# A change to a kernel

A Trainium2 kernel in Tile. Each change is traced through the code before it is run; then its result is given, and at the end why.

## The inputs

From the reference program:

~~~python
D_MODEL = 1024
BATCH = 1
SEQ = 512
DEPTH = 1
HEAD_DIM = 64
N_HEADS_FOX = 8
N_HEADS_DIL = 8
D_FOX = N_HEADS_FOX * HEAD_DIM
D_DIL = N_HEADS_DIL * HEAD_DIM
D_MIX = D_FOX + D_DIL
D_PROJ = 3 * D_FOX + 3 * D_DIL + N_HEADS_FOX
DIL_PATTERNS = ((128, 1), (512, 4), (2048, 16))
BLOCK = 128
ROPE_THETA = 10000.0
N_GROUPS = 4
EXPERTS_PER_GROUP = 8
N_EXPERTS = N_GROUPS * EXPERTS_PER_GROUP
TOP_K_INNER = 2
D_EXPERT = 512
EPS = 1e-6
NEG = -1e30
FORGET_BIAS_INIT = 3.0
kernel_name = "hymba_fox_dilated_hmoe_block"
_drawn_inputs = setup_inputs
def setup_inputs(seed: int = 0) -> dict:
    key = jax.random.key(seed)
    ks = jax.random.split(key, 20)
    f32 = jnp.float32
    def nrm(k, shape, scale):
        return jax.random.normal(k, shape, f32) * scale
    def gain(k, shape):
        return 1.0 + 0.02 * jax.random.normal(k, shape, f32)
    return {
        "x": jax.random.normal(ks[0], (BATCH, SEQ, D_MODEL), f32),
        "norm_mix": gain(ks[1], (DEPTH, D_MODEL)),
        "w_in": nrm(ks[2], (DEPTH, D_MODEL, D_PROJ), D_MODEL ** -0.5),
        "b_forget": FORGET_BIAS_INIT + 0.1 * jax.random.normal(ks[3], (DEPTH, N_HEADS_FOX), f32),
        "q_norm_fox": gain(ks[4], (DEPTH, HEAD_DIM)),
        "k_norm_fox": gain(ks[5], (DEPTH, HEAD_DIM)),
        "q_norm_dil": gain(ks[6], (DEPTH, HEAD_DIM)),
        "k_norm_dil": gain(ks[7], (DEPTH, HEAD_DIM)),
        "out_norm_fox": gain(ks[8], (DEPTH, D_FOX)),
        "out_norm_dil": gain(ks[9], (DEPTH, D_DIL)),
        "w_out": nrm(ks[10], (DEPTH, D_MIX, D_MODEL), D_MIX ** -0.5),
        "norm_ffn": gain(ks[11], (DEPTH, D_MODEL)),
        "w_router_group": nrm(ks[12], (DEPTH, D_MODEL, N_GROUPS), D_MODEL ** -0.5),
        "b_router_group": nrm(ks[13], (DEPTH, N_GROUPS), 0.01),
        "w_router_expert": nrm(ks[14], (DEPTH, N_GROUPS, D_MODEL, EXPERTS_PER_GROUP), D_MODEL ** -0.5),
        "b_router_expert": nrm(ks[15], (DEPTH, N_GROUPS, EXPERTS_PER_GROUP), 0.01),
        "w_gate": nrm(ks[16], (DEPTH, N_EXPERTS, D_MODEL, D_EXPERT), D_MODEL ** -0.5),
        "w_up": nrm(ks[17], (DEPTH, N_EXPERTS, D_MODEL, D_EXPERT), D_MODEL ** -0.5),
        "w_down": nrm(ks[18], (DEPTH, N_EXPERTS, D_EXPERT, D_MODEL), D_EXPERT ** -0.5),
    }
def setup_inputs(seed=0):
    import zlib
    import numpy as np
    out = dict(_drawn_inputs(seed))
    spreads = {}
    factors = {'q_norm_fox': 10.724,
     'k_norm_fox': 3.373,
     'q_norm_dil': 3.165,
     'k_norm_dil': 3.597,
     'out_norm_dil': 9.021,
     'b_router_group': 29.127,
     'b_router_expert': 25.109,
     'out_norm_fox': 7.506,
     'norm_ffn': 5.72}
    for name, (base, spread) in spreads.items():
        noise = np.random.default_rng([zlib.crc32(name.encode()), seed]).standard_normal(out[name].shape)
        drawn = base * np.exp(spread * noise) if base else spread * noise
        out[name] = __import__('jax').numpy.asarray(drawn.astype(out[name].dtype))
    for name, factor in factors.items():
        out[name] = (out[name] * factor).astype(out[name].dtype)
    return out
~~~

## The kernel

This version passes the check below. Parts that the changes do not touch are left out, as marked.

~~~python
import math
from contextlib import ExitStack
import numpy as np
import concourse.bass as bass
import concourse.tile as tile
from concourse import mybir
from concourse.masks import make_identity
F32 = mybir.dt.float32
F32R = mybir.dt.float32r
BF16 = mybir.dt.bfloat16
FP16 = mybir.dt.float16
I32 = mybir.dt.int32
AF = mybir.ActivationFunctionType
OP = mybir.AluOpType
AX = mybir.AxisListType
PSUM = bass.MemoryType.PSUM
EPS = 1e-6
BIG = 1e30
SEQ = (4, 5, 6, 7, 0, 1, 2, 3)
FIRST = SEQ[0]
K_SMALL = 84
K_GAIN = 256
K_TAB = 1664
PRM = dict(
# ... lines 25 to 36 left out
    g=[5, 10, 7, 12, 6, 1, 1],
    warm=[1, 9, 16],
    xr=[3, 4, 0],
    lw=[96, 109, 111, 111, 119, 116, 133, 137],
# ... lines 41 to 46 left out
def block(ctx, tc, A, out):
    nc = tc.nc
    v, act, pool, pe = nc.vector, nc.scalar, nc.gpsimd, nc.tensor
    ctx.enter_context(tc.manual_schedule())
    def spool(name, side, bufs=1):
        return tc.tile_pool(name=name, bufs=bufs, side=side, reuse_waits="tile")
# ... lines 53 to 57 left out
    pj = ctx.enter_context(tc.tile_pool(name="pj", bufs=2, space=PSUM))
    psS = ctx.enter_context(tc.tile_pool(name="psS", bufs=2, space=PSUM))
    psT = ctx.enter_context(tc.tile_pool(name="psT", bufs=2, space=PSUM))
    psO = ctx.enter_context(tc.tile_pool(name="psO", bufs=1, space=PSUM))
    psM = ctx.enter_context(tc.tile_pool(name="psM", bufs=1, space=PSUM))
    def pt_tile():
        return psT.tile([128, 4, 128], F32, name="pt")
    def warm(n):
        t = pt_tile()
        for j in range(n):
            pe.transpose(t[:, j % 4, :], ident, ident)
    ident = cp.tile([128, 128], F32, name="ident")
    make_identity(nc, ident)
    ks = cp.tile([128, K_SMALL], F32, name="ks")
# ... lines 72 to 75 left out
    mhalf = cp.tile([128, 16], F32, name="mhalf")
    pool.memset(mhalf, -0.5)
    ones1 = cp.tile([128, 1], F32, name="ones1")
    pool.memset(ones1, 1.0)
    hx = cp.tile([128, 4, 1024], F32, name="hx")
    xr = A["x"][0].rearrange("(i p) d -> p i d", p=128)
    xT = A["xt"].rearrange("(k p) t -> p k t", p=128)
    dmask = ap.tile([128, 512], F32, name="dmask", tag="bias1", bufs=1)
    cmask = ap.tile([128, 128], F32, name="cmask", bufs=1)
    ut = ap.tile([128, 512], F32, name="ut", tag="z", bufs=6)
    rope_t = ap.tile([128, 2, 2, 4, 64], F32, name="rope_t", tag="bias3", bufs=1)
    def bcast(a, n=128):
        return bass.AP(tensor=a.tensor, offset=a.offset, ap=[[0, n]] + list(a.ap))
    X = {}
    wsx = wp.tile([128, 768], F32R, name="wsx")
    wsb = wp.tile([128, 2048], F32R, name="wsb")
    wsa = wp.tile([128, 4096], F32R, name="wsa")
    wsu = wp.tile([128, 4096], F32R, name="wsu")
    wr = ex.tile([128, 4096], F32, name="wr")
    state = dict(raw=0, w=4)
    def raw_piece(j, n):
        return wr[:, 2 * n * j:2 * n * j + 2 * n].rearrange("p (a c) -> p a c", a=2)
    def split_piece(p, j):
        n = ncol(p)
        at = SPLIT_AT[state["w"] % 6 if p != FIRST else 6 + j]
        return [t[:, a:a + 2 * n].rearrange("p (a c) -> p a c", a=2) for t, a in at]
    SPLIT_AT = [((wsu, 0), (wsu, 768)), ((wsu, 1536), (wsu, 2304)), ((wsa, 0), (wsa, 768)), ((wsa, 1536), (wsa, 2304)),
                ((wsb, 0), (wsb, 768)), ((wsx, 0), (wsa, 3072)),
                ((wsa, 3312), (wsa, 2528)), ((wsa, 1744), (wsu, 0)), ((wsu, 784), (wsu, 1568)), ((wsu, 2352), (wsu, 3136))]
    W = {}
    def ncol(p):
        return 392 if p == FIRST else 384
    def load_w(p, parts=(0, 1, 2, 3), cut=(0, 2)):
        n = ncol(p)
        s = SEQ.index(p)
        c = 3072 * s + (64 if s else 0)
        w = W.setdefault(p, {})
        for j in parts:
            w[j] = raw_piece(state["raw"] % 4, n)
            state["raw"] += 1
            src = A["wq"][:, c + 2 * n * j:c + 2 * n * j + 2 * n].rearrange("p (a c) -> p a c", a=2)
            for lo, hi in zip(cut, cut[1:]):
                nc.sync.dma_start(w[j][:, lo:hi], src[:, lo:hi])
                yield
    def split_w(p, j, a=0, b=2):
        if a == 0:
            RW[p, j] = W[p][j]
            W[p][j] = split_piece(p, j)
            state["w"] += 1
        raw, (hi, lo) = RW[p, j], W[p][j]
        act.activation(hi[:, a:b], raw[:, a:b], AF.Copy)
        v.tensor_sub(lo[:, a:b], raw[:, a:b], hi[:, a:b])
    RW = {}
    ms = cp.tile([128, 4], F32, name="ms")
    r_x = cp.tile([128, 4], F32, name="r_x")
    epsr = cp.tile([128, 4], F32, name="epsr")
    kg = cp.tile([128, 1], F32, name="kg")
    XR = {}
    def load_xt(j):
        if j < 3:
            XR[j] = ap.tile([128, 2, 512], F32, name="xraw", tag=("PT0", "PT1", "bias3")[j], bufs=1)
        else:
            XR[j] = qkb[:, 1].rearrange("p (a b) d -> p a (b d)", a=2)
        cut = (0, 1, 2) if j == 0 else (0, 2)
        for lo, hi in zip(cut, cut[1:]):
            nc.sync.dma_start(XR[j][:, lo:hi], xT[:, 2 * j + lo:2 * j + hi, :])
            yield
    def split_x(j, cs=(0, 1)):
        if not X:
            X["h"] = ex.tile([128, 8, 512], F32R, name="xh")
            X["l"] = ex.tile([128, 8, 512], F32R, name="xl")
        xh, xl = X["h"], X["l"]
        for c in cs:
            k = 2 * j + c
            g = colv[:, k:k + 1]
            act.activation(xh[:, k, :], XR[j][:, c, :], AF.Copy, scale=g)
            v.scalar_tensor_tensor(xl[:, k, :], XR[j][:, c, :], g, xh[:, k, :], op0=OP.mult, op1=OP.subtract)
    def x_stat(i):
        scr = ap.tile([128, 1024], F32, name="scr", tag=("PT0", "PT1")[i % 2], bufs=1)
        act.activation(scr, hx[:, i, :], AF.Square, scale=1.0 / 32.0, accum_out=ms[:, i:i + 1])
    def x_rstd():
        pool.tensor_scalar(epsr, ms, EPS, None, op0=OP.add)
        pool.tensor_tensor(r_x, epsr, mhalf[:, 0:4], op=OP.pow)
        pool.tensor_scalar(epsr, epsr, EPS, None, op0=OP.mult)
    def load_rope():
        r = []
        for s in range(2):
            cs = ap.tile([128, 512], F32, name="cs", tag="z", bufs=6)
            nc.sync.dma_start(cs[:, :256], A["kt"][:, 256 * s:256 * s + 256])
            r.append(cs)
        gt = ap.tile([128, 512], F32, name="gains", tag="z", bufs=6)
        nc.sync.dma_start(gt[:, :K_GAIN], A["gains"])
        return r + [gt[:, :K_GAIN].rearrange("p (a s d) -> p a s d", a=2, s=2)]
    def prep_rope(r):
        for s in range(2):
            for a in range(2):
                pool.tensor_mul(rope_t[:, a, s], r[s][:, :256].rearrange("p (i d) -> p i d", d=64),
                                r[2][:, a, s].unsqueeze(1).to_broadcast([128, 4, 64]))
        for s in range(2):
            pool.tensor_scalar(rope_t[:, 1, s], rope_t[:, 1, s], -0.125, None, op0=OP.mult)
    def load_tabs():
        nc.sync.dma_start(dmask, A["kt"][:, 512:1024])
        nc.sync.dma_start(cmask, A["kt"][:, 1024:1152])
        nc.sync.dma_start(ut, A["kt"][:, 1152:1664])
    qkb = ex.tile([128, 2, 4, 256], F32, name="qkb")
    qks = ex.tile([128, 4, 512], F32R, name="qks")
    PJ, QK, V, QT, EB = {}, {}, {}, {}, []
    slot_x = ex.tile([128, 4096], F32, name="slotx")
    fz = cp.tile([128, 4, 8], F32, name="fz")
    def ip_mm(p, i, ks_):
        n = ncol(p)
        xh, xl = X["h"], X["l"]
        ps = PJ[p, i]
        t = slice(128 * i, 128 * i + 128)
        for k in ks_:
            wh, wl = (w[:, k % 2] for w in W[p][k // 2])
            pe.matmul(ps[:, :n], xh[:, k, t], wh, start=(k == 0), stop=False)
            pe.matmul(ps[:, :n], xh[:, k, t], wl, start=False, stop=False)
            pe.matmul(ps[:, :n], xl[:, k, t], wh, start=False, stop=(k == 7))
    def ip_half(p, i, half, mid):
        if half == 0 and (p, i) not in PJ:
            PJ[p, i] = pj.tile([128, 512], F32, name="pjt")
        ip_mm(p, i, range(4 * half, 4 * half + 2))
        mid()
        ip_mm(p, i, range(4 * half + 2, 4 * half + 4))
        if half == 1:
            ip_evac(p, i)
        elif EB:
            EB.pop()()
    def ip_evac(p, i):
        ps = PJ.pop((p, i))
        if i == 0:
            QK[p] = qkb[:, p % 2]
            V[p] = ap.tile([128, 4, 128], F32, name="v", bufs=3)
        sq = ap.tile([128, 256], F32, name="sq", bufs=1)
        ss = ap.tile([128, 8], F32, name="ss", bufs=4)
# ... lines 212 to 219 left out
    def ip_evac2(p, i, ps, ss):
# ... lines 221 to 225 left out
        nn = ap.tile([128, 4, 64], F32, name="nn", tag="bias0")
        ms_ = [ap.tile([128, 4, 64], F32, name="m1", tag="bias2", bufs=1), ap.tile([128, 4, 64], F32, name="m1v", bufs=1)]
# ... lines 228 to 253 left out
    cscr = nc.dram_tensor("c_scratch", (8, 512), F32).ap()
    lf = cp.tile([128, 4, 8], F32, name="lf")
    def forget():
        a, e, s, s2 = (ap.tile([128, 32], F32, name=f"f{n}", bufs=1) for n in "aest")
# ... lines 258 to 260 left out
        act.activation(e, a, AF.Exp, scale=-1.0)
# ... lines 262 to 277 left out
    def forget2():
        p = psM.tile([128, 512], F32, name="pm")
        for j in range(4):
            pe.matmul(p[:8, 128 * j:512], lf[:, j, :], ut[:, :512 - 128 * j], start=(j == 0), stop=(j == 3))
        csb = ap.tile([8, 512], F32, name="csb", tag="z", bufs=6)
        v.tensor_copy(csb, p[:8, :])
        nc.sync.dma_start(cscr, csb)
    BI = {}
    def bias_load(p, i):
        n = 128 * (i + 1)
        b = ap.tile([128, 2, n], F32, name=f"bias{i}", bufs=(2, 1, 1, 1)[i])
        BI[p, i] = b
        nc.sync.dma_start(b, bcast(cscr[2 * p:2 * p + 2, :n]))
        pool.tensor_add(b[:, :, n - 128:n], b[:, :, n - 128:n], cmask.unsqueeze(1).to_broadcast([128, 2, 128]))
    Z, PT, SQ = {}, {}, {}
    rg = cp.tile([128, 2, 4], F32, name="rg")
    MH, ML = {}, {}
    for p in range(8):
        if p == 0:
            mhl = [ex.tile([128, 2, 4, 2, 128], F32R, name=f"mhl0{c}") for c in "ab"]
        elif p == 4:
            mhl = [ex.tile([128, 4, 4, 2, 128], F32R, name="mhl1")]
        MH[p], ML[p] = ([t[:, :, p % 4, j] for t in mhl] for j in range(2))
    def s_mm(p, i):
        n = 128 * (i + 1)
        qh, ql, kh, kl = QT[p]
        pss = [psS.tile([128, 512], F32, name="ps_s") for _ in range(2)]
# ... lines 305 to 309 left out
        sm = ap.tile([128, 3, 2], F32, name="sm", bufs=6)
        for h in range(2):
            z = ap.tile([128, 512], F32, name="z", bufs=6)
# ... lines 313 to 318 left out
    def norm(p, i):
        n = 128 * (i + 1)
        sm = Z[p, i, 0][1]
        v.reciprocal(sm[:, 2, :], sm[:, 1, :])
        for h in range(2):
            z = Z[p, i, h][0]
            v.tensor_scalar(z[:, :n], z[:, :n], sm[:, 2, h:h + 1], None, op0=OP.mult)
    def p_tr(p, i):
        if i == 0:
            PT[p] = [ap.tile([128, 4, 512], F32, name=f"PT{h}", bufs=1) for h in range(2)]
        for h in range(2):
            t = pt_tile()
            z = Z.pop((p, i, h))[0]
            for j in range(i + 1):
                pe.transpose(t[:, j, :], z[:, 128 * j:128 * j + 128], ident)
            v.tensor_copy(PT[p][h][:, :i + 1, 128 * i:128 * i + 128], t[:, :i + 1, :])
    def pv(p):
        o = psO.tile([128, 512], F32, name="po")
# ... lines 337 to 343 left out
        for j, (hi, lo) in enumerate(zip(MH[p], ML[p])):
# ... lines 345 to 347 left out
        if p % 4 == 0:
            SQ[p // 4] = ap.tile([128, 512], F32, name="osum", bufs=1)
            act.activation(SQ[p // 4], o, AF.Square)
        else:
            sq = ap.tile([128, 512], F32, name="osq", tag="z", bufs=6)
            act.activation(sq, o, AF.Square)
            pool.tensor_add(SQ[p // 4], SQ[p // 4], sq)
    def ssq_mm(p):
        if p % 4 < 3:
            return
        g = p // 4
        sq = SQ.pop(g)
        m = psM.tile([128, 512], F32, name="pm")
        for i in range(4):
            pe.matmul(m[:, i:i + 1], sq[:, 128 * i:128 * i + 128], ones1, start=True, stop=True)
        v.tensor_scalar(rg[:, g], m[:, :4], 1.0 / 512.0, EPS, op0=OP.mult, op1=OP.add)
        pool.tensor_tensor(rg[:, g], rg[:, g], mhalf[:, 0:4], op=OP.pow)
    WO = {}
    w_out = A["w_out"][0].rearrange("(k p) d -> p k d", p=128)
    OPS = [(1, 0), (1, 1), (0, 0), (0, 1)]
    ORAW = ((3072, 3584, 0, 512), (1024, 1536, 2048, 2560))
    OUTS = [[(t, at + 1024 * k, at + 1024 * k + 512) for k, (t, at) in enumerate(x)]
            for x in ([(wsu, 0)] * 4, [(wsa, 0)] * 4, [(wsb, 0)] * 2 + [(wsu, 0)] * 2, [(wsa, 0)] * 4)]
    def load_wo(s, k):
        g, n = OPS[s]
        at = ORAW[s % 2][k]
        nc.sync.dma_start(wr[:, at:at + 1024].rearrange("p (k d) -> p k d", k=2),
                       w_out[:, 4 * g + k:4 * g + k + 2, 512 * n:512 * n + 512])
    def split_wo(s, k):
        i, (t, h, l) = ORAW[s % 2][k], OUTS[s][k]
        raw, hi, lo = wr[:, i:i + 512], t[:, h:h + 512], t[:, l:l + 512]
        act.activation(hi, raw, AF.Copy)
        v.tensor_sub(lo, raw, hi)
        WO[s, k] = (hi, lo)
    def op_mm(s, i, mid={}):
        g, n = OPS[s]
        ps = pj.tile([128, 512], F32, name="pjt")
        for k in range(4):
            for f in mid.get(k, ()):
                f()
            wh, wl = WO[s, k]
            p = 4 * g + k
            j, t = (i // 2, i % 2) if g == 0 else (0, i)
            pe.matmul(ps, MH[p][j][:, t], wh, start=(k == 0), stop=False)
            pe.matmul(ps, MH[p][j][:, t], wl, start=False, stop=False)
            pe.matmul(ps, ML[p][j][:, t], wh, start=False, stop=(k == 3))
        return s, i, ps
    def op_ev(s, i, ps, cut=(0, 512)):
        g, n = OPS[s]
        for lo, hi in zip(cut, cut[1:]):
            ns = slice(512 * n + lo, 512 * n + hi)
            v.scalar_tensor_tensor(hx[:, i, ns], ps[:, lo:hi], rg[:, g, i:i + 1], hx[:, i, ns], op0=OP.mult, op1=OP.add)
    at = {}
    LAG = PRM["lag"]
    def put(h, f, *a, front=False):
        x = at.setdefault(h, [])
        x.insert(0 if front else len(x), (f, a))
    def do(h):
        for f, a in at.pop(h, []):
            f(*a)
# ... lines 408 to 427 left out
    def part_of(w, c):
        return w[0][c % 2].rearrange("(h p k) f -> h p (k f)", h=2, p=128)[c // 2]
    def load_part(t, h, w, c):
        nc.sync.dma_start(t[:, 2048 * h:2048 * h + 2048], part_of(A[w], c))
    put(113, lambda: [load_part(slot_x, h, "w_gate", h) for h in range(2)])
    def load_x():
        for n, w in (("h", (("w_gate", 3), ("w_up", 0))), ("l", (("w_up", 1), ("w_up", 2)))):
            n = "x" + n
            X[n] = ex.tile([128, 4096], F32, name="slot" + n, tag=n)
            for h in range(2):
                load_part(X[n], h, *w[h])
    def load_q(n, w, c):
        X[n] = ex.tile([128, 2048], F32, name="slot" + n, tag=n)
        load_part(X[n], 0, w, c)
# ... lines 442 to 457 left out
    CS = load_rope()
    for i in range(4):
        nc.sync.dma_start(hx[:, i, :], xr[:, i, :])
    for i in range(4):
        PJ[FIRST, i] = (pj if i < 2 else psS).tile([128, 512], F32, name="pjt" if i < 2 else "ps_s")
# ... lines 463 to 476 left out
    PJ[SEQ[1], 0] = psO.tile([128, 512], F32, name="po")
    PJ[SEQ[1], 1] = psM.tile([128, 512], F32, name="pm")
# ... lines 479 to 497 left out
    UNITS = [(0, 0), (0, 1), (0, 2), (0, 3), (1, 0), (1, 1), (1, 2), (1, 3),
             (2, 0), (2, 1), (3, 0), (2, 2), (3, 1), (2, 3), (3, 2), (3, 3)]
    pend = []
# ... lines 501 to 513 left out
def moe(ctx, tc, A, out, G):
    nc = tc.nc
    v, act, pool, pe = nc.vector, nc.scalar, nc.gpsimd, nc.tensor
    hx, ident, mhalf, bcast, spool, pt_tile, warm, colv, colx, rb = (
        G[k] for k in ("hx", "ident", "mhalf", "bcast", "spool", "pt_tile", "warm", "colv", "colx", "rb"))
    pj, psS, psT, psO, psM, split_wo, OPS = (G[k] for k in ("pj", "psS", "psT", "psO", "psM", "split_wo", "OPS"))
    out = out[0]
    NS = 22
    NP = 16
    GONE = 1000
    G["st_ap"].close()
    me = ctx.enter_context(spool("me", "left"))
    wg, wu, wd = A["w_gate"][0], A["w_up"][0], A["w_down"][0]
    state = dict(n=0)
    MO = [(q, u) for q in range(NP) for u in range(3)]
    AT = {x: m for m, x in enumerate(MO)}
    CUT = [0] + PRM["cut"] + [1024]
    def place(m, c):
        n = 4 * m + c
        return units[n % NS]
    def src(m, c):
        q, u = MO[m]
        return (wg, wu, wd)[u][2 * q + c % 2].rearrange("(h p k) f -> h p (k f)", h=2, p=128)[c // 2]
    def rows(q, u, e, k):
        f, n = (1024, 2) if u == 2 else (512, 4)
        return place(AT[q, u], 2 * (k // n) + e)[:, f * (k % n):f * (k % n) + f]
    def load():
        m, c = divmod(state["n"], 4)
        state["n"] += 1
        if m < 3 * NP - 1:
            nc.sync.dma_start(place(m, c), src(m, c))
        elif m < 3 * NP and c == 3:
            for lo, hi in zip(CUT, CUT[1:]):
                for k in range(4):
                    nc.sync.dma_start(*(t.rearrange("p (k f) -> p k f", k=2)[:, :, lo:hi] for t in (place(m, k), src(m, k))))
    wrt = me.tile([128, 8, 36], F32, name="wrt")
    nc.sync.dma_start(wrt, A["wrt"].rearrange("p (k e) -> p k e", e=36))
    pool.tensor_mul(wrt, wrt, colv[:, 8:16].unsqueeze(2).to_broadcast([128, 8, 36]))
    IMP = dict(allow_small_or_imprecise_dtypes=True)
    io = me.tile([128, 128], F32, name="io")
    pool.iota(io, pattern=[[1, 128]], base=1, channel_multiplier=0, **IMP)
    offs = me.tile([128, 4], F32, name="offs")
    pool.iota(offs, pattern=[[-128, 4]], base=GONE + 1, channel_multiplier=0, **IMP)
    rev = me.tile([128, 32], F32, name="rev")
    pool.iota(rev, pattern=[[-1, 32]], base=32, channel_multiplier=0, **IMP)
    pidx = me.tile([128, 1], F32, name="pidx")
    pool.iota(pidx, pattern=[[0, 1]], base=0, channel_multiplier=1, **IMP)
    slt = me.tile([128, 128], BF16, name="slt")
    pool.tensor_scalar(slt, io, pidx, None, op0=OP.is_gt)
    one = me.tile([128, 128], BF16, name="one")
    pool.memset(one, 1.0)
    zero = me.tile([128, 128], BF16, name="zero")
    pool.memset(zero, 0.0)
    sl = ctx.enter_context(spool("sl", "left"))
    xg = sl.tile([128, 1024], F32, name="xg")
    pool.memset(xg, 0.0)
    spare = sl.tile([128, 2048], F32, name="slots")
    hd = nc.dram_tensor("h_scratch", (512, 1024), F32).ap()
    lslots = [sl.tile([128, 4096], F32, name=f"slot{j}") for j in range(1)]
    L = me.tile([128, 4, 36], F32, name="L")
    ms2 = me.tile([128, 4, 4], F32, name="ms2")
    def route_half(i, n):
        sq = ms2[:, i]
        scr = me.tile([128, 512], F32, name="scr", tag="sg")
        for c in range(1 + n):
            m = 512 // (1 + n)
            at = 512 * n + m * c
            act.activation(scr[:, m * c:m * c + m], hx[:, i, at:at + m], AF.Square, scale=1.0 / 32.0,
                           accum_out=sq[:, n + c:n + c + 1])
        t = pt_tile()
        for k in range(4):
            pe.transpose(t[:, k, :], hx[:, i, 512 * n + 128 * k:512 * n + 128 * k + 128], ident)
        if n:
            pool.tensor_tensor(sq[:, 0:1], sq[:, 0:1], sq[:, 1:2], op=OP.add)
            pool.tensor_scalar(sq[:, 2:3], sq[:, 2:3], sq[:, 0:1], EPS, op0=OP.add, op1=OP.add)
            pool.tensor_tensor(sq[:, 3:4], sq[:, 2:3], mhalf[:, 0:1], op=OP.pow)
            nc.sync.dma_start(hd[128 * i:128 * i + 128], hx[:, i, :])
        hT = me.tile([128, 4, 128], F32, name="hT", tag=("yh", "yl")[n])
        act.activation(hT, t, AF.Copy)
        return hT
    def route_logit(i, n, hT):
        pl = psM.tile([128, 512], F32, name="pm")
        for k in range(4):
            pe.matmul(pl[:, :36], hT[:, k, :], wrt[:, 4 * n + k, :], start=(k == 0), stop=(k == 3))
        if n == 0:
            v.tensor_copy(L[:, i, :], pl[:, :36])
            return
        r = ms2[:, i, 3:4]
        v.scalar_tensor_tensor(L[:, i, :], L[:, i, :], r, rb, op0=OP.mult, op1=OP.add)
        v.scalar_tensor_tensor(L[:, i, :], pl[:, :36], r, L[:, i, :], op0=OP.mult, op1=OP.add)
    def tmp(n, *shape, dt=F32, tag=None):
        return me.tile([128] + list(shape), dt, name=n, tag=tag or n)
    def bc(a, *shape):
        return a.to_broadcast([128] + list(shape))
    mg, fp = tmp("mg", 4, 1), tmp("fp", 4, 1)
    t4 = pen = tmp("t4", 4, 4)
    rt = me.tile([128, 4, 96], F32, name="rt", tag="ohs")
    zm, top, key, mr = rt[:, :, 0:40], rt[:, :, 40:48], rt[:, :, 48:56], rt[:, :, 56:96]
# ... lines 612 to 614 left out
    def top2(i):
# ... lines 616 to 635 left out
        yield
    def run(gens, n=99):
        for _ in range(n):
            for g in gens:
                next(g, None)
    HTS = {}
    gen = [top2(i) for i in range(4)]
    op_mm, op_ev, UNITS, pend = (G[k] for k in ("op_mm", "op_ev", "UNITS", "pend"))
    due_b = []
    def route_b():
        i, n = due_b.pop(0)
        route_logit(i, n, HTS.pop((i, n)))
    def route_u(s, i):
        n = OPS[s][1]
        HTS[i, n] = route_half(i, n)
        due_b.append((i, n))
    code = tmp("code", 4, 32)
    PR = {}
    def ranks(tiles):
        pr = PR[tiles[0]] = psO.tile([128, 4, 128], F32, name="po")
        for i in tiles:
            for j in range(i + 1):
                pe.matmul(pr[:, i, :32], slt if j == i else one, mb[:, j, :], start=(j == 0), stop=(j == i))
    def code_of(a, b):
        v.tensor_mul(code[:, a:b], mb[:, a:b], PR.pop(a)[:, a:b, :32])
    OHN, OHB = {}, {}
    def pick_a(q, a=0, b=4):
        oh = OHB if q else OHN
        if q not in oh:
            oh[q] = me.tile([128, 4, 128], BF16, name="ohb", bufs=2) if q else me.tile([128, 4, 128], F32, name="ohn")
        v.tensor_tensor(oh[q][:, a:b].rearrange("p i (e s) -> p i e s", e=2),
                        code[:, a:b, 2 * q:2 * q + 2].unsqueeze(3).to_broadcast([128, b - a, 2, 64]),
                        io[:, :64].unsqueeze(1).unsqueeze(1).to_broadcast([128, b - a, 2, 64]), op=OP.is_equal)
    def pick_h():
        OHB[0] = me.tile([128, 4, 128], BF16, name="ohb", bufs=2)
        act.activation(OHB[0], OHN[0], AF.Copy)
    XT = {}
    gr, g3 = tmp("gr", 4, 34), tmp("g3", 3, 4, 34, dt=BF16)
    gt = gr[:, :, 2:34]
    pool.iota(gr[:, :, 1], pattern=[[128, 4]], base=-GONE, channel_multiplier=1, **IMP)
    def part(h, k):
        return h[:, 512 * (k // 4):512 * (k // 4) + 512].rearrange("p (c k) -> p k c", k=4)[:, k % 4]
    ID, GT, OH, HT, YH = {}, {}, {}, {}, {}
    def pick_g(q):
        p = psM.tile([128, 512], F32, name="pm")
        for i in range(4):
            for j in range(3):
                c = g3[:, j, i, 0:1]
                c = bass.AP(tensor=c.tensor, offset=c.offset, ap=[list(c.ap[0]), [2 + 2 * q, 2], [1, 2]])
                pe.matmul(p[:, 0:4], OHB[q][:, i, :], c, start=(i == 0 and j == 0), stop=(i == 3 and j == 2))
        ID[q] = me.tile([128, 3], F32, name="idf", bufs=3)
        v.tensor_copy(ID[q], p[:, 0:3])
        v.tensor_copy(ID[q][64:128, 2:3], p[64:128, 3:4])
    def x_first(ks, tiles):
        for k in ks:
            o = FT[k // 4][:, k % 4, :]
            for i in tiles:
                pe.matmul(o, part(hx[:, i, :], k), OHN[0][:, i, :], start=False, stop=(k % 4 == 3 and i == 3))
    def x_first_ev():
        XT[0] = G["m2_"].tile([128, 8, 128], F32, name="xT")
        for k in range(8):
            x, t, g = XT[0][:, k, :], FT[k // 4][:, k % 4, :], colx[:, k:k + 1]
            if k % 2:
                act.activation(x, t, AF.Copy, scale=g)
            else:
                v.tensor_scalar(x, t, g, None, op0=OP.mult)
    def rows_in(q):
        at = me.tile([128, 1], F32, name="rat")
        ix = me.tile([128, 1], I32, name="rix")
        pool.tensor_scalar(at, ID[q][:, 1:2], float(GONE), None, op0=OP.add)
        pool.tensor_copy(ix, at)
        pool.indirect_dma_start(xg[:, :], None, hd[:, :], bass.IndirectOffsetOnAxis(ap=ix[:, :1], axis=0),
                                bounds_check=511, oob_is_err=False)
    def x_rows(q, g):
        p = (psM.tile([128, 4, 128], F32, name="pm") if g else psO.tile([128, 4, 128], F32, name="po"))
        for k in range(4):
            pe.transpose(p[:, k, :], part(xg, 4 * g + k), ident)
        if g == 0:
            XT[q] = G["m2_"].tile([128, 8, 128], F32, name="xT")
        v.tensor_mul(XT[q][:, 4 * g:4 * g + 4, :], p, colx[:, 4 * g:4 * g + 4].unsqueeze(2).to_broadcast([128, 4, 128]))
    def oh_s(q):
        OH[q] = G["m2_"].tile([128, 1024], F32R, name="ohs", tag="xT") if q == NP - 1 else me.tile([128, 512], F32R, name="ohs")
        at = tmp("at", 4)
        v.tensor_scalar(at, offs, ID[q][:, 1:2], None, op0=OP.add)
        v.tensor_tensor(OH[q][:, :512].rearrange("p (i t) -> p i t", t=128), at.unsqueeze(2).to_broadcast([128, 4, 128]),
                        io.unsqueeze(1).to_broadcast([128, 4, 128]), op=OP.is_equal)
    def early():
        G["st_wp"].close()
        nonlocal units
        sp = ctx.enter_context(spool("sp", "right"))
        r0 = sp.tile([128, 4096], F32, name="slotr0")
        r6 = ctx.enter_context(spool("sl2", "left")).tile([128, 2048], F32, name="slotr6")
        r5, r1 = (G["ex"].tile([128, 4096], F32, name="slot" + n, tag=n) for n in ("mhl1", "wr"))
        r4 = [G["ex"].tile([128, 2048], F32, name="slot" + n, tag=n) for n in ("mhl0a", "mhl0b")]
        G["m2_"] = ctx.enter_context(spool("m2", "right"))
        sp = ctx.enter_context(spool("sp2", "right"))
        r7 = [sp.tile([128, 2048], F32, name=f"slotr7{c}") for c in "ab"]
        units = [t[:, 2048 * h:2048 * h + 2048] for t in [G["slot_x"], G["X"]["xh"], G["X"]["xl"]] + lslots + [r5, r1, r0] for h in range(2)]
        units = units[:2] + [spare] + units[2:6] + [G["X"]["qkb"], G["X"]["qks"]] + units[6:12] + r4[:1] + units[12:] + [r6] + r4[1:] + r7
        for n in [2] + list(range(9, NS)):
            state["n"] = n
            load()
    units = []
    route_u(*UNITS[8])
    for u in range(10, 16):
        y = pend.pop(0)
        op_ev(*y)
        pend.append(op_mm(*UNITS[u], {1: [route_b] * len(due_b), 2: [lambda: route_u(*y[:2])]}))
        if u in (12, 13):
            run(gen[:1], PRM["g"][u - 12])
        if u == 14:
            run(gen[:1])
        if u in (14, 15):
            run(gen[1:2], PRM["g"][u - 12])
    xr = PRM["xr"]
    y = pend.pop(0)
    op_ev(*y, cut=(0, 256, 512))
    FT = [x.tile([128, 4, 128], F32, name=n) for x, n in ((pj, "pjt"), (psS, "ps_s"))]
    run(gen[1:2])
    ranks([0, 1])
    code_of(0, 2)
    pick_a(0, 0, 2)
    route_b()
    route_u(*y[:2])
    early()
    for t in FT:
        pe.matmul(t, zero, one.unsqueeze(1).to_broadcast([128, 4, 128]), start=True, stop=False)
    x_first(range(xr[0]), (0, 1))
    run(gen[2:3], PRM["g"][4])
    route_b()
    x_first(range(xr[0], 8), (0, 1))
    run(gen[2:], 9 - PRM["g"][4])
    ranks([2])
    run(gen[3:], PRM["g"][5])
    code_of(2, 3)
    pick_a(0, 2, 3)
    pool.tensor_copy(gr[:, :, 0:1], ms2[:, :, 3:4])
    x_first(range(xr[1]), (2,))
    run(gen[3:])
    ranks([3])
    x_first(range(xr[1], 8), (2,))
    warm(xr[2])
    code_of(3, 4)
    pick_a(0, 3, 4)
    x_first(range(8), (3,))
    x_first_ev()
    pick_h()
    def gates():
        sg_, e12 = tmp("sg_", 4, 1), tmp("e12", 4, 1)
        z = zm[:, :, :32]
        v.tensor_sub(t4, L[:, :, 0:4], bc(mg, 4, 4))
        v.tensor_sub(e12, m2, m1)
        v.tensor_sub(z, z, bc(m1, 4, 32))
        act.activation(t4, t4, AF.Exp)
        act.activation(e12, e12, AF.Exp)
        act.activation(z, z, AF.Exp)
        v.reduce_sum(sg_, t4, axis=AX.X)
        v.scalar_tensor_tensor(e12, e12, 1.0, sg_, op0=OP.add, op1=OP.mult)
        v.tensor_mul(z, z, mb)
        v.reciprocal(e12, e12)
        v.tensor_mul(gt, z, bc(e12, 4, 32))
        t = rt[:, :, 0:34]
        v.tensor_copy(g3[:, 0], gr)
        v.tensor_sub(t, gr, g3[:, 0])
        v.tensor_copy(g3[:, 1], t)
        v.tensor_sub(g3[:, 2], t, g3[:, 1])
    def mm_in(q, u, fill=()):
        p = psS.tile([128, 512], F32, name="ps_s")
        for k in range(8):
            for e in range(2):
                pe.matmul(p[64 * e:64 * e + 64, :], XT[q][:, k, 64 * e:64 * e + 64], rows(q, u, e, k),
                          start=(k == 0), stop=(k == 7))
            if k % 4 == 3:
                load()
                load()
            for j in range(k * len(fill) // 8, (k + 1) * len(fill) // 8):
                fill[j]()
        if u == 0:
            GT[q] = me.tile([128, 512], F32, name="sg")
            act.activation(GT[q], p, AF.Silu, scale=ID[q][:, 0:1])
        else:
            v.scalar_tensor_tensor(GT[q], p, ID[q][:, 0:1], GT[q], op0=OP.mult, op1=OP.mult)
    def h_t(q):
        t = pt_tile()
        for k in range(4):
            pe.transpose(t[:, k, :], GT[q][:, 256 * (k // 2):256 * (k // 2) + 256].rearrange("p (c k) -> p k c", k=2)[:, k % 2], ident)
        HT[q] = me.tile([128, 4, 128], F32, name="hTt", tag="sg")
        act.activation(HT[q], t, AF.Copy)
    DN = {}
    def mm_down(q, ns):
        for n in ns:
            DN[q, n] = pj.tile([128, 512], F32, name="pjt")
        for k in range(4):
            for n in ns:
                for e in range(2):
                    pe.matmul(DN[q, n][64 * e:64 * e + 64, :], HT[q][:, k, 64 * e:64 * e + 64],
                              rows(q, 2, e, k)[:, 512 * n:512 * n + 512], start=(k == 0), stop=(k == 3))
            if 1 in ns and k % 2:
                load()
                load()
    def y_pair(q):
        return [me.tile([128, 512], F32R, name=f"y{c}", tag=f"y{c}") for c in "hl"]
    def ev_down(q, n):
        yh, yl = YH[q, n] = y_pair(q)
        p = DN.pop((q, n))
        g = ID[q][:, 2:3]
        act.activation(yh, p, AF.Copy, scale=g)
        v.scalar_tensor_tensor(yl, p, g, yh, op0=OP.mult, op1=OP.subtract)
    OV = {}
    def over_prep():
        p = psO.tile([128, 512], F32, name="po")
# ... lines 847 to 858 left out
        c2 = me.tile([128, 4, 32], F32, name="c2", tag="L")
        pool.tensor_scalar(nxt, te, 128.0, -64.0, op0=OP.mult, op1=OP.add)
        pool.tensor_add(c2, code, nxt.unsqueeze(1).to_broadcast([128, 4, 32]))
        nt = me.tile([128, 1], I32, name="nt")
# ... lines 863 to 865 left out
        OV.update(lo=te, hi=cur, scr=nxt, c2=c2, gi=gi, nt=nt)
    def over_loop():
        lo, hi, a, c2, gi = (OV[k] for k in ("lo", "hi", "scr", "c2", "gi"))
        trips = nc.values_load(OV["nt"][0:1, 0:1], min_val=0, max_val=15,
                               skip_runtime_bounds_check_because="no more than 15 experts can have over 64 of the 1024 choices, and the rows beyond the first 64 fill no more than 15 blocks of 128")
        ef, ei = tmp("ef", 1), me.tile([128, 1], I32, name="ei")
        eo, ctg, sel = tmp("eo", 32), tmp("ctg", 4, 3), tmp("sel", 4, 1)
        Q = NP
        with tc.For_i(0, trips, 1):
# ... lines 875 to 878 left out
            W = []
# ... lines 880 to 887 left out
            big = me.tile([128, 4, 128], F32, name="big", tag="sg")
            t1 = me.tile([128, 4, 32], F32, name="t1", tag="yh")
# ... lines 890 to 898 left out
            p = psM.tile([128, 512], F32, name="pm")
            for i in range(4):
                pe.matmul(p[:, :3], big[:, i, :], ctg[:, i, :], start=(i == 0), stop=(i == 3))
            idf = me.tile([128, 3], F32, name="idf", bufs=3)
# ... lines 903 to 908 left out
            gl = me.tile([128, 512], F32, name="sg")
            for u in range(2):
                p = psS.tile([128, 512], F32, name="ps_s")
# ... lines 912 to 919 left out
            for n in range(2):
                p = pj.tile([128, 512], F32, name="pjt")
# ... lines 922 to 929 left out
    def comb(q, n, i, store=False):
# ... lines 931 to 934 left out
        else:
            p = psO.tile([128, 512], F32, name="po") if i in (0, 2) else psM.tile([128, 512], F32, name="pm")
        oh = OH[q][:, 128 * i:128 * i + 128]
        pe.matmul(p, oh, yh, start=True, stop=False)
        pe.matmul(p, oh, yl, start=False, stop=True)
        v.tensor_add(hx[:, i, ns], hx[:, i, ns], p)
        if store:
            nc.sync.dma_start(out[128 * i:128 * i + 128, ns], hx[:, i, ns])
    def finish():
        seg = [(NP - 1, lo, hi) for lo, hi in zip(CUT, CUT[1:])]
        def down(q, lo, hi):
            p = pj.tile([128, 512], F32, name="pjt")
            for k in range(4):
                for e in range(2):
                    pe.matmul(p[64 * e:64 * e + 64, :hi - lo], HT[q][:, k, 64 * e:64 * e + 64],
                              rows(q, 2, e, k)[:, lo:hi], start=(k == 0), stop=(k == 3))
            return p
        yy = {}
        def ev(q, lo, hi, p):
            n = hi - lo
            if lo in (0, 512):
                yy["at"] = lo
                yy["t"] = y_pair(q) if lo == 0 else [me.tile([128, 512], F32R, name="yt", tag="ohn"), OH[q][:, 512:]]
            y = [t[:, lo - yy["at"]:hi - yy["at"]] for t in yy["t"]]
            g = ID[q][:, 2:3]
            act.activation(y[0], p[:, :n], AF.Copy, scale=g)
            v.scalar_tensor_tensor(y[1], p[:, :n], g, y[0], op0=OP.mult, op1=OP.subtract)
            return y
        y = ev(*seg[0], down(*seg[0]))
        for c, (q, lo, hi) in enumerate(seg):
            n, ns = hi - lo, slice(lo, hi)
            if c + 1 < len(seg):
                nxt = down(*seg[c + 1])
            os = []
            for j in range(2):
                o = psS.tile([128, 512], F32, name="ps_s") if j else psM.tile([128, 512], F32, name="pm")
# ... lines 971 to 975 left out
                os.append(o)
            if c + 1 < len(seg):
                y = ev(*seg[c + 1], nxt)
            for j, o in enumerate(os):
                v.tensor_add(hx[:, 2 * j:2 * j + 2, ns], hx[:, 2 * j:2 * j + 2, ns], o)
                nc.sync.dma_start(out[256 * j:256 * j + 256, ns].rearrange("(i p) n -> p i n", p=128),
                                  hx[:, 2 * j:2 * j + 2, ns])
    gates()
    def combs(q, n):
        for i in range(4):
            comb(q, n, i)
    def pick(q):
        pick_g(q)
        if q:
            rows_in(q)
    pick_a(1)
    for q in range(NP):
        mm_in(q, 0, [lambda: None, lambda: pick(0), lambda: pick(1)] if q == 0 else
              [lambda: None, lambda: combs(0, 0), lambda: ev_down(0, 1)] if q == 1 else [])
        if q + 2 < NP:
            pick_a(q + 2)
        mm_in(q, 1)
        if q + 2 < NP:
            pick_g(q + 2)
# ... lines 1000 to 1022 left out
def host(x, norm_mix, w_in, b_forget, q_norm_fox, k_norm_fox, q_norm_dil, k_norm_dil, out_norm_fox, out_norm_dil,
# ... lines 1024 to 1026 left out
    S, D = 512, 64
# ... lines 1028 to 1040 left out
    def cols(a):
        return a.reshape(-1, 128).T
    def rows(a):
        return np.broadcast_to(a.reshape(1, -1), (128, a.size))
    pad = np.zeros((128, 6), f)
    sw = [g[0][np.r_[0:64, 32:64, 0:32]] for g in (q_norm_dil, k_norm_dil)]
    ks = np.concatenate([cols(norm_mix[0]), cols(norm_ffn[0]), cols(out_norm_fox[0]), cols(out_norm_dil[0]),
                         cols(np.tile(q_norm_fox[0], 2)), cols(np.tile(k_norm_fox[0], 2)), pad,
# ... lines 1049 to 1061 left out
def kernel(**inputs):
# ... lines 1063 to 1067 left out
    A = {k: nc.dram_tensor(f"in_{k}_dram", a.shape, mybir.dt.from_np(a.dtype), kind="ExternalInput").ap()
         for k, a in arrays.items()}
    out = nc.dram_tensor("out_0_dram", (1, 512, 1024), F32, kind="ExternalOutput").ap()
# ... lines 1071 to 1075 left out
~~~

## The check

Each version is built for the chip and then run in the instruction-level simulator with its race detector on. The run must end, and the outputs must be finite and agree with the reference within bounds. A version can fail by a data race, a semaphore race, a deadlock, NaN or inf, wrong values, a read of memory that it has not written, or a refusal by the build. The simulator fills memory that was never written with NaN and refuses most reads of bytes that still belong to an earlier tile. Tile gives a tile its slot at its first write; tiles of one tag take their slots in the order in which the code first writes them, while other ready work may be reordered; a deadlock over slots is found when the kernel is built. The race detector takes semaphore waits and drains, with what follows from them, as order. Queue order serves between TensorE's matmuls and transposes, except in the row-tile case below; on another engine it does not order a compute instruction's write after an earlier compute instruction's read, whatever the distance. It also counts as data races, when nothing orders them, two engines on one PSUM bank and 32-partition quadrant, reads included; two matmuls from different row tiles of one tiling mode into one bank and quadrant; and two Pool instructions in which different Q7 cores both read or both write the same 16 partitions, the cores being counted from each operand's start partition. A wait on an engine's compute instruction covers its earlier compute instructions. Most reads of SBUF or PSUM bytes last written under another tensor's name are refused, padding included.

## Change 1, to the kernel above

~~~diff
--- before.py
+++ after.py
@@ -34,9 +34,10 @@
     fg=[31, 62, 82],
     wo=[[115, 118, 114, 115], [126, 131, 127, 135], [135, 141, 141, 144], [145, 145, 146, 145]],
     rv=[[4, 0, 0], [4, 0, 1], [4, 0, 2], [4, 0, 3], [5, 0, 0], [5, 0, 1], [5, 0, 2], [7, 0, 1]],
-    g=[5, 10, 7, 12, 6, 1, 1],
+    g=[5, 10, 7, 3, 3],
+    sh=[14, 13],
     warm=[1, 9, 16],
-    xr=[3, 4, 0],
+    xr=[3, 6],
     lw=[96, 109, 111, 111, 119, 116, 133, 137],
     cut=[256, 512, 768, 896],
     lx=133,
@@ -567,7 +568,8 @@
     sl = ctx.enter_context(spool("sl", "left"))
     xg = sl.tile([128, 1024], F32, name="xg")
     pool.memset(xg, 0.0)
-    spare = sl.tile([128, 2048], F32, name="slots")
+    ha = sl.tile([128, 2, 2, 1024], FP16, name="ha", tag="slots")
+    rbig = me.tile([128, 2], F32, name="rbig")
     hd = nc.dram_tensor("h_scratch", (512, 1024), F32).ap()
     lslots = [sl.tile([128, 4096], F32, name=f"slot{j}") for j in range(1)]
     L = me.tile([128, 4, 36], F32, name="L")
@@ -587,9 +589,12 @@
             pool.tensor_tensor(sq[:, 0:1], sq[:, 0:1], sq[:, 1:2], op=OP.add)
             pool.tensor_scalar(sq[:, 2:3], sq[:, 2:3], sq[:, 0:1], EPS, op0=OP.add, op1=OP.add)
             pool.tensor_tensor(sq[:, 3:4], sq[:, 2:3], mhalf[:, 0:1], op=OP.pow)
-            nc.sync.dma_start(hd[128 * i:128 * i + 128], hx[:, i, :])
+            if i < 2:
+                pool.tensor_scalar(rbig[:, i:i + 1], sq[:, 3:4], 1024.0, None, op0=OP.mult)
         hT = me.tile([128, 4, 128], F32, name="hT", tag=("yh", "yl")[n])
         act.activation(hT, t, AF.Copy)
+        if n:
+            act.dma_start(hd[128 * i:128 * i + 128], hx[:, i, :])
         return hT
     def route_logit(i, n, hT):
         pl = psM.tile([128, 512], F32, name="pm")
@@ -658,21 +663,42 @@
                 pe.matmul(pr[:, i, :32], slt if j == i else one, mb[:, j, :], start=(j == 0), stop=(j == i))
     def code_of(a, b):
         v.tensor_mul(code[:, a:b], mb[:, a:b], PR.pop(a)[:, a:b, :32])
-    OHN, OHB = {}, {}
+    OHB = {}
+    OH0 = [me.tile([128, 2, 128], d, name="oh0" + n) for d, n in ((FP16, "h"), (F32R, "r"))]
     def pick_a(q, a=0, b=4):
-        oh = OHB if q else OHN
-        if q not in oh:
-            oh[q] = me.tile([128, 4, 128], BF16, name="ohb", bufs=2) if q else me.tile([128, 4, 128], F32, name="ohn")
-        v.tensor_tensor(oh[q][:, a:b].rearrange("p i (e s) -> p i e s", e=2),
+        if q:
+            OHB[q] = me.tile([128, 4, 128], BF16, name="ohb", bufs=2)
+        o = OHB[q] if q else OH0[a // 2][:, a % 2:a % 2 + b - a]
+        v.tensor_tensor(o.rearrange("p i (e s) -> p i e s", e=2),
                         code[:, a:b, 2 * q:2 * q + 2].unsqueeze(3).to_broadcast([128, b - a, 2, 64]),
                         io[:, :64].unsqueeze(1).unsqueeze(1).to_broadcast([128, b - a, 2, 64]), op=OP.is_equal)
     def pick_h():
         OHB[0] = me.tile([128, 4, 128], BF16, name="ohb", bufs=2)
-        act.activation(OHB[0], OHN[0], AF.Copy)
+        for j in range(2):
+            act.activation(OHB[0][:, 2 * j:2 * j + 2], OH0[j], AF.Copy)
     XT = {}
-    gr, g3 = tmp("gr", 4, 34), tmp("g3", 3, 4, 34, dt=BF16)
-    gt = gr[:, :, 2:34]
-    pool.iota(gr[:, :, 1], pattern=[[128, 4]], base=-GONE, channel_multiplier=1, **IMP)
+    gr, g3 = tmp("gr", 4, 36), tmp("g3", 3, 4, 36, dt=BF16)
+    gt = gr[:, :, 4:36]
+    pool.memset(gr[:, 0:2, 2:3], 1.0 / 1024.0)
+    for j in (1, 3):
+        pool.iota(gr[:, :, j], pattern=[[128, 4]], base=-GONE, channel_multiplier=1, **IMP)
+    def split_h(i, parts):
+        h = hx[:, i, :]
+        hi, lo = (ha[:, c, i] for c in range(2))
+        if 0 in parts:
+            act.activation(hi, h, AF.Copy, scale=rbig[:, i:i + 1])
+        if 1 in parts:
+            v.scalar_tensor_tensor(lo, h, rbig[:, i:i + 1], hi, op0=OP.mult, op1=OP.subtract)
+    HR = {}
+    def raw_hi(i, cs=(0, 1)):
+        if i not in HR:
+            HR[i] = G["sp2"].tile([128, 2, 1024], F32R, name=f"hr{i}", tag=f"slotr7{'ab'[i - 2]}")
+        for c in cs:
+            act.activation(HR[i][:, 0, 512 * c:512 * c + 512], hx[:, i, 512 * c:512 * c + 512], AF.Copy)
+    def raw_lo(i, eng, cs=(0, 1)):
+        for c in cs:
+            n = slice(512 * c, 512 * c + 512)
+            eng.tensor_sub(HR[i][:, 1, n], hx[:, i, n], HR[i][:, 0, n])
     def part(h, k):
         return h[:, 512 * (k // 4):512 * (k // 4) + 512].rearrange("p (c k) -> p k c", k=4)[:, k % 4]
     ID, GT, OH, HT, YH = {}, {}, {}, {}, {}
@@ -680,8 +706,8 @@
         p = psM.tile([128, 512], F32, name="pm")
         for i in range(4):
             for j in range(3):
-                c = g3[:, j, i, 0:1]
-                c = bass.AP(tensor=c.tensor, offset=c.offset, ap=[list(c.ap[0]), [2 + 2 * q, 2], [1, 2]])
+                c = g3[:, j, i, 0:1] if q else g3[:, j, i, 2:3]
+                c = bass.AP(tensor=c.tensor, offset=c.offset, ap=[list(c.ap[0]), [4 + 2 * q if q else 2, 2], [1, 2]])
                 pe.matmul(p[:, 0:4], OHB[q][:, i, :], c, start=(i == 0 and j == 0), stop=(i == 3 and j == 2))
         ID[q] = me.tile([128, 3], F32, name="idf", bufs=3)
         v.tensor_copy(ID[q], p[:, 0:3])
@@ -690,7 +716,9 @@
         for k in ks:
             o = FT[k // 4][:, k % 4, :]
             for i in tiles:
-                pe.matmul(o, part(hx[:, i, :], k), OHN[0][:, i, :], start=False, stop=(k % 4 == 3 and i == 3))
+                for c in range(2):
+                    h = part(HR[i][:, c] if i > 1 else ha[:, c, i], k)
+                    pe.matmul(o, h, OH0[i // 2][:, i % 2, :], start=False, stop=(k % 4 == 3 and i == 3 and c == 1))
     def x_first_ev():
         XT[0] = G["m2_"].tile([128, 8, 128], F32, name="xT")
         for k in range(8):
@@ -700,10 +728,8 @@
             else:
                 v.tensor_scalar(x, t, g, None, op0=OP.mult)
     def rows_in(q):
-        at = me.tile([128, 1], F32, name="rat")
         ix = me.tile([128, 1], I32, name="rix")
-        pool.tensor_scalar(at, ID[q][:, 1:2], float(GONE), None, op0=OP.add)
-        pool.tensor_copy(ix, at)
+        v.tensor_scalar(ix, ID[q][:, 1:2], float(GONE), None, op0=OP.add)
         pool.indirect_dma_start(xg[:, :], None, hd[:, :], bass.IndirectOffsetOnAxis(ap=ix[:, :1], axis=0),
                                 bounds_check=511, oob_is_err=False)
     def x_rows(q, g):
@@ -729,57 +755,75 @@
         r4 = [G["ex"].tile([128, 2048], F32, name="slot" + n, tag=n) for n in ("mhl0a", "mhl0b")]
         G["m2_"] = ctx.enter_context(spool("m2", "right"))
         sp = ctx.enter_context(spool("sp2", "right"))
-        r7 = [sp.tile([128, 2048], F32, name=f"slotr7{c}") for c in "ab"]
+        G["sp2"] = sp
         units = [t[:, 2048 * h:2048 * h + 2048] for t in [G["slot_x"], G["X"]["xh"], G["X"]["xl"]] + lslots + [r5, r1, r0] for h in range(2)]
-        units = units[:2] + [spare] + units[2:6] + [G["X"]["qkb"], G["X"]["qks"]] + units[6:12] + r4[:1] + units[12:] + [r6] + r4[1:] + r7
-        for n in [2] + list(range(9, NS)):
+        units = units[:2] + units[6:7] + units[2:6] + [G["X"]["qkb"], G["X"]["qks"]] + units[7:12] + r4[:1] + units[12:] + [r6] + r4[1:]
+        for n in [2] + list(range(9, NS - 3)):
             state["n"] = n
             load()
+    def late(p, tag):
+        units.append(p.tile([128, 2048], F32, name=tag, tag=tag))
+        load()
     units = []
     route_u(*UNITS[8])
     for u in range(10, 16):
         y = pend.pop(0)
         op_ev(*y)
-        pend.append(op_mm(*UNITS[u], {1: [route_b] * len(due_b), 2: [lambda: route_u(*y[:2])]}))
+        mid = {1: [route_b] * len(due_b), 2: [lambda: route_u(*y[:2])]}
+        if u == 15:
+            mid[3] = [route_b, lambda: ranks([0, 1])]
+        for i in range(2):
+            if u == PRM["sh"][i] + 1:
+                split_h(i, (1,))
+        if u == 15:
+            run(gen[1:2])
+        pend.append(op_mm(*UNITS[u], mid))
         if u in (12, 13):
             run(gen[:1], PRM["g"][u - 12])
         if u == 14:
             run(gen[:1])
-        if u in (14, 15):
-            run(gen[1:2], PRM["g"][u - 12])
+            run(gen[1:2], PRM["g"][2])
+        for i in range(2):
+            if u == PRM["sh"][i]:
+                split_h(i, (0,))
     xr = PRM["xr"]
     y = pend.pop(0)
+    early()
+    raw_hi(2)
+    code_of(0, 2)
+    run(gen[2:3], PRM["g"][3])
     op_ev(*y, cut=(0, 256, 512))
     FT = [x.tile([128, 4, 128], F32, name=n) for x, n in ((pj, "pjt"), (psS, "ps_s"))]
-    run(gen[1:2])
-    ranks([0, 1])
-    code_of(0, 2)
     pick_a(0, 0, 2)
-    route_b()
     route_u(*y[:2])
-    early()
     for t in FT:
         pe.matmul(t, zero, one.unsqueeze(1).to_broadcast([128, 4, 128]), start=True, stop=False)
     x_first(range(xr[0]), (0, 1))
-    run(gen[2:3], PRM["g"][4])
+    run(gen[2:3])
+    raw_hi(3, (1,))
+    raw_hi(3, (0,))
+    raw_lo(2, v)
+    raw_lo(3, pool)
     route_b()
     x_first(range(xr[0], 8), (0, 1))
-    run(gen[2:], 9 - PRM["g"][4])
     ranks([2])
-    run(gen[3:], PRM["g"][5])
+    run(gen[3:], PRM["g"][4])
     code_of(2, 3)
     pick_a(0, 2, 3)
     pool.tensor_copy(gr[:, :, 0:1], ms2[:, :, 3:4])
+    pool.tensor_copy(gr[:, 2:4, 2:3], ms2[:, 2:4, 3:4])
     x_first(range(xr[1]), (2,))
     run(gen[3:])
     ranks([3])
     x_first(range(xr[1], 8), (2,))
-    warm(xr[2])
     code_of(3, 4)
     pick_a(0, 3, 4)
     x_first(range(8), (3,))
     x_first_ev()
     pick_h()
+    late(G["sp2"], "slotr7a")
+    late(G["sp2"], "slotr7b")
+    late(sl, "slots")
     def gates():
         sg_, e12 = tmp("sg_", 4, 1), tmp("e12", 4, 1)
         z = zm[:, :, :32]
@@ -794,7 +838,7 @@
         v.tensor_mul(z, z, mb)
         v.reciprocal(e12, e12)
         v.tensor_mul(gt, z, bc(e12, 4, 32))
-        t = rt[:, :, 0:34]
+        t = rt[:, :, 0:36]
         v.tensor_copy(g3[:, 0], gr)
         v.tensor_sub(t, gr, g3[:, 0])
         v.tensor_copy(g3[:, 1], t)
@@ -954,7 +998,7 @@
             n = hi - lo
             if lo in (0, 512):
                 yy["at"] = lo
-                yy["t"] = y_pair(q) if lo == 0 else [me.tile([128, 512], F32R, name="yt", tag="ohn"), OH[q][:, 512:]]
+                yy["t"] = y_pair(q) if lo == 0 else [me.tile([128, 512], F32R, name="yt"), OH[q][:, 512:]]
             y = [t[:, lo - yy["at"]:hi - yy["at"]] for t in yy["t"]]
             g = ID[q][:, 2:3]
             act.activation(y[0], p[:, :n], AF.Copy, scale=g)
@@ -990,7 +1034,7 @@
             rows_in(q)
     pick_a(1)
     for q in range(NP):
-        mm_in(q, 0, [lambda: None, lambda: pick(0), lambda: pick(1)] if q == 0 else
+        mm_in(q, 0, [lambda: None] * 5 + [lambda: (pick(0), pick(1))] + [lambda: None] * 2 if q == 0 else
               [lambda: None, lambda: combs(0, 0), lambda: ev_down(0, 1)] if q == 1 else [])
         if q + 2 < NP:
             pick_a(q + 2)
~~~

### Trace

**1. The diff, hunk by hunk.**
- `PRM`: `g` has five entries, `sh=[14, 13]` is new, `xr` has two entries.
- `sl`/`me` tiles: `spare` gives way to `ha` (FP16 [128,2,2,1024], tag `slots`), and `rbig` [128,2] is new.
- `route_half`: Pool writes `rbig` for tiles 0 and 1; the `hd` store moves to the ACT queue, after `hT`.
- `OHN` is replaced by `OH0` (FP16 for tiles 0 and 1, F32R for 2 and 3); `pick_a` and `pick_h` follow.
- `gr`/`g3` grow from 34 to 36 columns. `split_h`, `raw_hi`, `raw_lo` are new, with `HR` in `sp2`, tags `slotr7a`/`slotr7b`.
- `pick_g` column pattern; `x_first` runs two matmuls per tile; `rows_in` makes its index on Vector.
- `early`: 19 units, then three through `late`. The schedule around units 14 and 15 is reordered.
- `gates` width 36; `yt` gets its own tag; `pick(0)`/`pick(1)` now share one fill in the first `mm_in`.

**2. Unit ring.** The base list has seven 4096-wide tiles, so 14 halves. The new list is 2 + 1 + 4 + 2 + 5 + 1 + 2 + 1 + 1 = 19. Index 2 is half 0 of the `lslots` tile; indices 3..6 are still the `xh` and `xl` halves that `load_x` filled with chunks 3 to 6; 7 and 8 are `qkb` and `qks`. Index 9 is `units[7]`, the other `lslots` half. `range(9, NS - 3)` loads 9..18 and leaves `state["n"]` at 19. Each `late` appends first and then loads, giving n = 19, 20, 21 at indices 19, 20, 21. The first `mm_in` starts with n = 22 and 22 units, so `n % NS` is valid and maps to index 0. No chunk is dropped or doubled.

**3. Are `hx` and `rbig` final when split?** `route_u(*UNITS[8])` shows unit 8 evacuated, so at u=10 the pending entry is unit 9. The trips are:
- u=11 evacuates (3,0), finishing tile 0; its `route_u` writes `rbig[:,0]`.
- u=13 evacuates (3,1), finishing tile 1; mid 2 writes `rbig[:,1]`. After that `op_mm`, `split_h(1,(0,))` runs.
- u=14 runs `split_h(1,(1,))` first and `split_h(0,(0,))` last; u=15 runs `split_h(0,(1,))`.
- u=15 evacuates (3,2), finishing tile 2, before `raw_hi(2)`.
- The last `op_ev` finishes tile 3 before `raw_hi(3, ...)`.

Every split reads a completed row block, and `hi` precedes `lo` each time.

**4. `due_b` and the generators.** At u=15 `due_b` holds (3,0) from u=14, so mid 1 pops one. Mid 2 adds (2,1) and mid 3's `route_b` pops it. After the loop `route_u` adds (3,1) and the remaining `route_b` takes it. The removed post-loop `route_b` is the one that moved. Tile 1's generator is exhausted by `run(gen[1:2])` before `op_mm(15)`, so `mb[:, 0:2]` precedes `ranks([0, 1])`. Generator 2 starts after `L[:,2]` is complete, generator 3 after (3,1). The body of `top2` is partly left out; nothing printed makes it depend on the old interleaving.

**5. PSUM and slot order.** `ranks([0,1])` takes `psO`, read by `code_of(0,2)` before `ranks([2])` takes it again. `hT` tag `yl`: (1,1) is consumed at u=14 mid 1, (2,1) is written at u=15 mid 2 and consumed in mid 3, (3,1) comes later. Could PE block itself in mid 3? `route_logit` waits for ACT's copy of transposes issued earlier on PE, and `ranks` waits for Vector work written before this unit. Neither waits on later PE work. `FT[0]` takes a `pj` slot after units 14 and 15 have had their `op_ev`.

**6. `early()` moved ahead of the last `op_ev`.** It closes `wp` and retakes `mhl1`, `wr`, `mhl0a`, `mhl0b`. Their last readers are matmuls of `op_mm(15)` and of earlier units, and the earlier splits, all already written. `op_ev` reads only `ps`, `rg` and `hx`. Pools carry `reuse_waits="tile"`, so `raw_hi(2)` on ACT waits for those matmuls, which do not need it.

**7. `HR`, `ha` and `late` share tags.** `HR[2]` is 2·1024·4 = 8192 bytes, as is a [128,2048] F32 unit; `ha` is 4·1024·2 = 8192. Last readers are the `x_first` matmuls, all written before `late`. The loads wait on PE, while PE's next work uses units already loaded. No slot cycle appears. The readers of a late unit see bytes written under the new tile by its DMA.

**8. Operands and values.** `x_first` pairs FP16 with FP16 for tiles 0 and 1 and F32R with F32R for 2 and 3, into F32 PSUM. The F32R tiles are written as F32R by ACT, Vector and Pool, and Pool touches only SBUF. Could FP16 overflow? `rbig` is 1024 times the reciprocal rms over 1024 elements, so |value| ≤ 32·1024 = 32768, below 65504. `hi + lo` keeps about 22 bits. The bank is opened by the `zero` matmul with `start=True`, and later ones add: the Trainium skill's PSUM page says a matmul without `first_mm` accumulates where the bit is set. Only c == 1 of tile 3 carries `stop`.

**9. Scale columns.** For q=0 the pattern starts at column 2 with step 2: columns 2, 3, 4, 5, that is scale, index, two gates. For q>0 it is 0, 1, 4+2q, 5+2q; at q=15, 34 and 35, the last of 36. Column 2 is 1/1024 for tiles 0 and 1 by `memset`, and r for 2 and 3 by `tensor_copy`, matching how each tile entered `x_first`. Columns 1 and 3 come from `iota`, 4..35 from `gt`. All 36 are written before `g3` is formed. `rt[:, :, 0:36]` stays inside the dead `zm` range.

**10. `hd` and `rows_in`.** The store is issued from ACT, which the Trainium skill's DMA page lists as a hardware-descriptor issuer. That page warns that no queue orders a read behind an earlier DMA's write; the gather is on Pool, and the wait is Tile's tracked dependency on `hd`, not queue order. The index `ID + 1000` is an exact integer: 0..511 for a filled slot and 1000 for an empty one, excluded by `bounds_check=511`. Vector writes `ix` directly, then Pool reads it.

**11. The `pick` fills.** Eight fills over eight k values give one per k; index 5 runs `pick(0)` and `pick(1)` at k=5. `ID[0]` is then ready for the Silu after the loop. `pick_a(2)` takes the `ohb` slot only after `pick_g(0)`.

**12. Space.** `ohn` (2048) leaves and `yt` (2048) arrives. `oh0h` adds 512, `oh0r` 1024, `gr`, `g3` and `rbig` about 110; `rat` leaves. Growth is about 1.6 KiB in `me`. The total cannot be formed, since lines 53 to 57, 612 to 614 and `over_prep` are partly left out.

**13. Weighing.** No ordering, index or scale fault emerged. The riskiest new access is the mixed-scale `x_first` read of `ha` and `HR`; it is closed by `gr[:, 0:2, 2:3]` holding 1/1024 and by `late` coming after `x_first_ev`. The remaining doubt is the small growth of `me`, then strided F32R stationary operands. The forecast is a pass.

Verdict before the run: it passes the check (chance of passing: 77 in 100).

### Result

The version passed the check. It also gave the right result on a Trainium2 chip.

## Why change 1 passed

A near version was refused by the build:

~~~text
AssertionError: scalar_tensor_tensor: in0 lowers to [[4096, 128], [512, 2], [1, 4], [4, 128]], which has 3 free dimensions of more than one element; the compiler back end takes at most two besides the partition dimension (contiguous dimensions merge: slice or rearrange the operand so that they do, or issue one scalar_tensor_tensor per outer index) (the compiler back end: "ScalarTensorTensor instruction requires 2D or 3D inputs")
  line 1116, in kernel: block(ctx, tc, A, out)
  line 514, in block: moe(ctx, tc, A, out, locals())
  line 777, in moe: split_h(i, (1,))
  line 691, in split_h: v.scalar_tensor_tensor(lo, h, rbig[:, i:i + 1], hi, op0=OP.mult, op1=OP.subtract)
~~~

From that version to this one:

~~~diff
--- before.py
+++ after.py
@@ -569,5 +569,5 @@
     xg = sl.tile([128, 1024], F32, name="xg")
     pool.memset(xg, 0.0)
-    ha = sl.tile([128, 2, 2, 8, 128], FP16, name="ha", tag="slots")
+    ha = sl.tile([128, 2, 2, 1024], FP16, name="ha", tag="slots")
     rbig = me.tile([128, 2], F32, name="rbig")
     hd = nc.dram_tensor("h_scratch", (512, 1024), F32).ap()
@@ -684,6 +684,6 @@
         pool.iota(gr[:, :, j], pattern=[[128, 4]], base=-GONE, channel_multiplier=1, **IMP)
     def split_h(i, parts):
-        h = hx[:, i, :].rearrange("p (h c k) -> p h k c", h=2, k=4)
-        hi, lo = (ha[:, c, i].rearrange("p (h k) c -> p h k c", h=2) for c in range(2))
+        h = hx[:, i, :]
+        hi, lo = (ha[:, c, i] for c in range(2))
         if 0 in parts:
             act.activation(hi, h, AF.Copy, scale=rbig[:, i:i + 1])
@@ -718,5 +718,5 @@
             for i in tiles:
                 for c in range(2):
-                    h = part(HR[i][:, c], k) if i > 1 else ha[:, c, i, k, :]
+                    h = part(HR[i][:, c] if i > 1 else ha[:, c, i], k)
                     pe.matmul(o, h, OH0[i // 2][:, i % 2, :], start=False, stop=(k % 4 == 3 and i == 3 and c == 1))
     def x_first_ev():
~~~

The easiest place to break was the operand shape in `split_h`. `x_first` needs each group k as the stride-4 columns that `part` picks, so the reordering has to happen either when `ha` is written or when it is read.

The near version did it at the write: `hx[:, i, :].rearrange("p (h c k) -> p h k c", h=2, k=4)`. That view steps 512, 1 and 4 elements over counts 2, 4 and 128. No two of these merge, so `scalar_tensor_tensor` received three free dimensions, and the build refused `split_h(i, (1,))`. The rule, at most two free dimensions besides the partition, comes from the message. In that build `split_h(1, (0,))` is traced one unit earlier, at u=13, and its `activation` on the same view was not the call refused.

This version keeps `h = hx[:, i, :]` and `ha[:, c, i]`, each one contiguous run of 1024 elements. The reordering moves to the read, `part(HR[i][:, c] if i > 1 else ha[:, c, i], k)`, which takes a 512-column slice and one `k % 4`, leaving one free dimension of 128 elements at stride 4 for the matmul. Values are unchanged, because `hi` and `lo` share the layout of `hx` and `raw_hi` already used it.

The trace in hindsight. The pass was reached without testing the place the near version broke. Step 8 checked dtypes, engines, FP16 range and accumulation for `split_h` and `x_first`, but never counted free dimensions of the `scalar_tensor_tensor` operands. Steps 2, 3, 7, 9 and 11 recount correctly: 19 units then three late ones, tiles 0 and 1 complete before their splits, 8192 bytes per shared slot, columns up to 35, one fill per k.

Step 12 is false in one figure: "`gr`, `g3` and `rbig` about 110"; the growth is 32 + 48 + 8 = 88 bytes unpadded. Step 4 rests on `top2`, whose body is partly left out, and step 12 left the total open. The result settles the space doubt and the strided F32R stationary operands.

To carry over. When a layout reorder moves between the write and the read of a staged tile, count each `scalar_tensor_tensor` operand's free dimensions after contiguous ones merge: the build refused three, while the same reorder taken as a one-dimensional strided slice at the matmul passed.
